# A change to a kernel

A Trainium2 kernel in raw Bass. Each change is traced through the code before it is run; then its result is given, and at the end why.

## The inputs

From the reference program:

~~~python
D_MODEL = 1024
BATCH = 1
SEQ = 512
DEPTH = 1
HEAD_DIM = 64
N_ATTN_HEADS = 8
ATTN_WIDTH = N_ATTN_HEADS * HEAD_DIM
N_CONV_GROUPS = 8
CONV_WIDTH = D_MODEL - ATTN_WIDTH
CONV_K = 3
IN_WIDTH = 3 * ATTN_WIDTH + 3 * CONV_WIDTH
DILATED_BRANCHES = ((128, 1), (512, 4), (2048, 16))
MAX_HALF = max(w // 2 for w, _ in DILATED_BRANCHES)
Q_BLOCK = 128
N_EXPERTS = 32
TOP_K = 4
D_FF = D_MODEL
SWIGLU_ALPHA = 1.702
SWIGLU_LIMIT = 7.0
EXPERT_BLOCK = 256
RMS_EPS = 1e-5
NEG_INF = -1e30
kernel_name = "hybrid_dilated_attn_shortconv_moe_encoder"
_drawn_inputs = setup_inputs
def setup_inputs(seed: int = 0) -> dict:
    key = jax.random.key(seed)
    ks = jax.random.split(key, 16)
    f32 = jnp.float32
    def gain(k, n):
        return jnp.ones((DEPTH, n), f32) + 0.02 * jax.random.normal(k, (DEPTH, n), f32)
    return {
        "x": jax.random.normal(ks[0], (BATCH, SEQ, D_MODEL), f32),
        "mix_norm_g": gain(ks[1], D_MODEL),
        "w_in": jax.random.normal(ks[2], (DEPTH, D_MODEL, IN_WIDTH), f32) * D_MODEL ** -0.5,
        "conv_w": jax.random.normal(ks[3], (DEPTH, CONV_K, CONV_WIDTH), f32) * CONV_K ** -0.5,
        "attn_out_norm_g": gain(ks[4], ATTN_WIDTH),
        "conv_out_norm_g": gain(ks[5], CONV_WIDTH),
        "w_out": jax.random.normal(ks[6], (DEPTH, D_MODEL, D_MODEL), f32) * D_MODEL ** -0.5,
        "ffn_norm_g": gain(ks[7], D_MODEL),
        "w_router": jax.random.normal(ks[8], (DEPTH, D_MODEL, N_EXPERTS), f32) * D_MODEL ** -0.5,
        "b_router": 0.01 * jax.random.normal(ks[9], (DEPTH, N_EXPERTS), f32),
        "w_gate_up": jax.random.normal(ks[10], (DEPTH, N_EXPERTS, D_MODEL, 2 * D_FF), f32) * D_MODEL ** -0.5,
        "b_gate_up": 0.01 * jax.random.normal(ks[11], (DEPTH, N_EXPERTS, 2 * D_FF), f32),
        "w_down": jax.random.normal(ks[12], (DEPTH, N_EXPERTS, D_FF, D_MODEL), f32) * D_FF ** -0.5,
        "b_down": 0.01 * jax.random.normal(ks[13], (DEPTH, N_EXPERTS, D_MODEL), f32),
        "final_norm_g": jnp.ones((D_MODEL,), f32) + 0.02 * jax.random.normal(ks[14], (D_MODEL,), f32),
    }
def setup_inputs(seed=0):
    import zlib
    import numpy as np
    out = dict(_drawn_inputs(seed))
    spreads = {}
    factors = {'b_gate_up': 8.0, 'b_down': 8.0, 'final_norm_g': 2.873}
    for name, (base, spread) in spreads.items():
        noise = np.random.default_rng([zlib.crc32(name.encode()), seed]).standard_normal(out[name].shape)
        drawn = base * np.exp(spread * noise) if base else spread * noise
        out[name] = __import__('jax').numpy.asarray(drawn.astype(out[name].dtype))
    for name, factor in factors.items():
        out[name] = (out[name] * factor).astype(out[name].dtype)
    return out
~~~

## The kernel

This version passes the check below. Parts that the changes do not touch are left out, as marked.

~~~python
from contextlib import ExitStack
import math
import concourse.bass as bass
from concourse import mybir
P = 128
F32 = mybir.dt.float32
F32R = mybir.dt.float32r
I32 = mybir.dt.int32
U32 = mybir.dt.uint32
ALU = mybir.AluOpType
ACT = mybir.ActivationFunctionType
AX = mybir.AxisListType
SEQ, D_MODEL = 512, 1024
TT = SEQ // P
KD = D_MODEL // P
HEADS, HEAD_DIM = 8, 64
AW = HEADS * HEAD_DIM
CW = D_MODEL - AW
NA, NC_ = AW // P, CW // P
BRANCHES = ((128, 1), (512, 4), (2048, 16))
E, TOPK = 32, 4
D_FF = D_MODEL
EPS = 1e-5
# ... lines 24 to 30 stand in the diff
ROWS = E * SEQ
NONE = 65535
MASKED = -1e30
def front_chunks():
# ... lines 35 to 43 left out
def build(nc, x, mix_norm_g, w_in, conv_w, attn_out_norm_g, conv_out_norm_g, w_out, ffn_norm_g,
          w_router, b_router, w_gate_up, b_gate_up, w_down, b_down, final_norm_g, out):
    chunks = front_chunks()
    N_IN = len(chunks)
    N_FRONT = N_IN + D_MODEL // (2 * P)
    tiles_of = [TT if c[0] == "v" else 2 for c in chunks]
# ... lines 50 to 56 stand in the diff
    def sem(name):
        return ctx.enter_context(nc.semaphore(name))
    def overlay(offset, *tensors):
        with ExitStack() as c:
            if offset:
                c.enter_context(nc.sbuf_tensor(f"before_{tensors[0][0]}", [P, offset // 4], F32))
            got = [c.enter_context(nc.sbuf_tensor(n, s, d)) for n, s, d in tensors]
        return got if len(got) > 1 else got[0]
    with ctx:
        raw01 = sb("raw01", [P, RAW_FRONT, CHUNK])
        hi01 = sb("hi01", [P, SPLIT_FRONT, CHUNK], F32R)
        lo01 = sb("lo01", [P, SPLIT_FRONT, CHUNK], F32R)
# ... lines 69 to 77 left out
        ss_f, std_f, rstd_f = (stats[:, 52 + TT * i:56 + TT * i] for i in range(3))
# ... lines 79 to 88 left out
        scatter_list = sb("scatter_list", [P, 4], U32)
        extra_sb = sb("extra_sb", [P, 1], I32)
        g_ffn_row = sb("g_ffn_row", [P, D_MODEL])
        w_r = sb("w_r", [P, KD, E])
        b_r = sb("b_r", [P, E])
        K, W = 1024, 896
        merged = overlay(0, ("merged", [P, KD, SEQ], F32))
        x_scaled = overlay(0, ("x_scaled", [P, TT, D_MODEL], F32))
        xnT_hi, xnT_lo = overlay(16 * K, ("xnT_hi", [P, KD, SEQ], F32R), ("xnT_lo", [P, KD, SEQ], F32R))
        qk_hi, qk_lo = overlay(48 * K, ("qk_hi", [P, 2, 2, SEQ], F32R), ("qk_lo", [P, 2, 2, SEQ], F32R))
        v_hi, v_lo = overlay(64 * K, ("v_hi", [P, TT, AW], F32R), ("v_lo", [P, TT, AW], F32R))
        x_sb = overlay(64 * K, ("x_sb", [P, TT, D_MODEL], F32))
        probs, pT_hi, pT_lo = overlay(80 * K, ("probs", [P, TT, SEQ], F32), ("pT_hi", [P, TT, SEQ], F32R),
                                      ("pT_lo", [P, TT, SEQ], F32R))
        diff, step4, step16, seen, seen_b, seen_c = overlay(
            80 * K, ("diff", [P, W], I32), ("step4", [P, W], I32), ("step16", [P, W], I32),
            ("seen", [P, W], F32), ("seen_b", [P, W], F32), ("seen_c", [P, W], F32))
        absd, log_m, bias_h, gb_sb, gc_sb, u_sb, z_sb, sq_sb, tap = overlay(
            104 * K, ("absd", [P, W], F32), ("log_m", [P, W], F32), ("bias_h", [P, W], F32),
            ("gb_sb", [P, SEQ], F32), ("gc_sb", [P, SEQ], F32), ("u_sb", [P, 2, SEQ], F32),
            ("z_sb", [P, SEQ + 2], F32), ("sq_sb", [P, 2, SEQ], F32), ("tap", [P, SEQ], F32))
        mT_hi, mT_lo = overlay(16 * K, ("mT_hi", [P, KD, SEQ], F32R), ("mT_lo", [P, KD, SEQ], F32R))
        x1 = overlay(48 * K, ("x1", [P, TT, D_MODEL], F32))
        x1T = overlay(64 * K, ("x1T", [P, KD, SEQ], F32))
        xn = overlay(32 * K, ("xn", [P, TT, D_MODEL], F32))
        b_raw_gu = overlay(80 * K, ("b_raw_gu", [2 * E, 2 * D_FF], F32))
        sq_x1, b_raw_dn = overlay(126 * K, ("sq_x1", [P, D_MODEL], F32), ("b_raw_dn", [2 * E, D_FF], F32))
        pick, iota_n = overlay(28 * K, ("pick", [P, TT, P], F32), ("iota_n", [P, P], F32))
        (logits, top_v, top_i, top_f, gexp, gsum, ex_e, chosen, chosen_p, mask, rank, dest_f, dest, entry,
         iota_e, base_e, tok_i, before, cnt_f, empty) = overlay(
            88 * K, ("logits", [P, TT, E], F32), ("top_v", [P, TT, 8], F32), ("top_i", [P, TT, 8], U32),
            ("top_f", [P, TT, TOPK], F32), ("gexp", [P, TT, TOPK], F32), ("gsum", [P, 2, TT], F32),
            ("ex_e", [P, TT, TOPK], F32), ("chosen", [P, TT, TOPK, E], F32),
            ("chosen_p", [P, TT, TOPK, E], F32), ("mask", [P, TT, E], F32), ("rank", [P, TT, E], F32),
            ("dest_f", [P, TT * TOPK], F32), ("dest", [P, TT * TOPK], U32),
# ... lines 124 to 129 stand in the diff
            ("aT_hi", [P, KD, P], F32R), ("aT_lo", [P, KD, P], F32R))
        x_got, gate_in, lin_in, sig_in = overlay(
            32 * K, ("x_got", [P, D_MODEL], F32), ("gate_in", [P, D_FF], F32),
            ("lin_in", [P, D_FF], F32), ("sig_in", [P, D_FF], F32))
        y_out = overlay(64 * K, ("y_out", [P, D_MODEL], F32))
        b_hl, raw2 = overlay(98 * K, ("b_hl", [2 * E, 3 * D_FF], F32R), ("raw2", [P, 2, CHUNK], F32))
        g_fin_row = overlay(80 * K, ("g_fin_row", [P, D_MODEL], F32))
# ... lines 137 to 160 left out
        mix_ready, mix_taken = sem("mix_ready"), sem("mix_taken")
        x1_turned, x1T_act_ready, x1T_dve_ready = sem("x1_turned"), sem("x1T_act_ready"), sem("x1T_dve_ready")
        router_ready = sem("router_ready")
        ss_1_ready, var_1_ready, std_1_ready, rstd_1_ready = (
# ... lines 165 to 171 stand in the diff
        entry_made, entry_ready = sem("entry_made"), sem("entry_ready")
        extra_ready = sem("extra_ready")
        lists_emptied, lists_ready = sem("lists_emptied"), sem("lists_ready")
        b_loaded, b_hi_ready, b_ready = sem("b_loaded"), sem("b_hi_ready"), sem("b_ready")
        w_loaded = [sem(f"w_loaded{i}") for i in range(RAW)]
# ... lines 177 to 181 left out
        sel_dn_ready, sel_dn_used = sem("sel_dn_ready"), sem("sel_dn_used")
        gu_clamped, sig_ready = sem("gu_clamped"), sem("sig_ready")
        lin_gated, act_ready = sem("lin_gated"), sem("act_ready")
        act_turned, aT_hi_ready, aT_lo_ready = sem("act_turned"), sem("aT_hi_ready"), sem("aT_lo_ready")
# ... lines 186 to 202 stand in the diff
            return j * JOB + (2 * GU_CHUNKS + i)
        def last_dn_chunk(j, i):
            return (j * JOB) + (GU_CHUNKS + i)
        GU0 = [i for i in range(GU_CHUNKS)]
# ... lines 207 to 209 left out
        assert JOB % RAW == 0 and JOB % SPLIT == 0
# ... lines 211 to 214 left out
        def fixed(eng, value):
            return value if isinstance(value, int) else eng.snap(eng.to_reg(value))
# ... lines 217 to 222 left out
        def jobs_end(eng):
            eng.wait_ge(extra_ready, 1)
            extra = eng.value_load(extra_sb[0:1, 0:1], min_val=0, max_val=TT - 1)
            return eng.snap(extra * E + E)
        def wait_used(eng, s):
            if s < N_IN:
                eng.wait_ge(proj_ready, first_tile[s + 1])
            elif (s - N_IN) % 2 == 0:
                eng.wait_ge(mix_half_used, (s - N_IN) // 2 + 1)
            else:
                eng.wait_ge(mix_ready, 2 * TT * ((s - N_IN) // 2 + 1))
        def wait_split_slot(eng, m):
            if m == 0:
# ... lines 236 to 243 stand in the diff
            for t in range(TT):
                sp.dma_start(x_sb[:, t, :], x[0, t * P:(t + 1) * P, :]).then_inc(x_loaded[t], 16)
            w_in_v = w_in[0].rearrange("(k p) n -> p k n", p=P)
            for s in range(N_FRONT):
                if s >= RAW_FRONT:
                    sp.wait_ge(front_hi, s - RAW_FRONT + 1)
                    sp.wait_ge(front_lo, s - RAW_FRONT + 1)
                slot = raw01[:, s % RAW_FRONT, :]
                for n in range(2):
# ... lines 253 to 256 left out
                    else:
                        c = 2 * (s - N_IN) + n
                        src, dst = w_out[0, c * P:(c + 1) * P, :], slot[:, n * D_MODEL:(n + 1) * D_MODEL]
                    sp.dma_start(dst, src).then_inc(front_loaded[s % RAW_FRONT], 16)
            def load_gu(e, i, m, slot_no):
                wait_slot(m, slot_no)
                sp.dma_start(raw_slot(slot_no % RAW), w_gate_up[0, e, i * P:(i + 1) * P, :])\
                  .then_inc(w_loaded[slot_no % RAW], 16)
            def load_dn(e, i, m, slot_no):
                wait_slot(m, slot_no)
                sp.dma_start(raw_slot(slot_no % RAW).rearrange("p (i n) -> p i n", i=2),
                             w_down[0, e, 2 * i * P:2 * (i + 1) * P, :].rearrange("(i p) n -> p i n", p=P))\
                  .then_inc(w_loaded[slot_no % RAW], 16)
            def wait_slot(m, slot_no):
                if not isinstance(m, int) or m >= RAW:
                    sp.wait_ge(w_hi_ready, m - (RAW - 1))
                    sp.wait_ge(w_lo_ready, m - (RAW - 1))
                elif m < RAW_FRONT:
                    s = N_IN + m
                    sp.wait_ge(front_hi, s + 1)
                    sp.wait_ge(front_lo, s + 1)
                elif m == RAW_FRONT:
                    sp.wait_ge(conv_ready, NC_)
                    sp.wait_ge(sq_attn_summed, NA)
                    sp.wait_ge(sq_conv_summed, NC_)
                    sp.wait_ge(scores_taken, HEADS * TT)
            def job(j):
                e, before_e = fixed(sp, expert(j)), fixed(sp, expert(j - 1))
# ... lines 285 to 291 left out
            end = jobs_end(sp)
            with sp.Fori(2, end) as j:
                job(j)
            for i in range(DN_CHUNKS):
                load_dn(E - 1, i, last_dn_chunk(end - 1, i), DN_LAST[i])
            sp.wait_ge(b_ready, 1)
            sp.dma_start(g_fin_row[:, :], final_norm_g.partition_broadcast(P)).then_inc(g_fin_loaded, 16)
            stored, used = fixed(sp, end * 16), fixed(sp, end * JOB)
            sp.wait_ge(y_stored, stored)
# ... lines 301 to 315 stand in the diff
            steps = 0
            def made(ins):
                nonlocal steps
                steps += 1
                ins.then_inc(pool_step, 1)
                pool.wait_ge(pool_step, steps)
            pool.iota(diff[:, :], pattern=[[-1, W]], base=(TT - 1) * P, channel_multiplier=1).then_inc(consts_made, 1)
# ... lines 323 to 325 left out
            pool.affine_select(out=ident[:, :], in_=ident[:, :], compare_op=ALU.not_equal, fill=1.0, base=0,
                               pattern=[[-1, P]], channel_multiplier=1).then_inc(consts_made, 1)
            pool.memset(ones[:, :], 1.0).then_inc(consts_made, 1)
            pool.memset(z_sb[:, :], 0.0).then_inc(consts_made, 1)
            made(pool.memset(sel_all[:, :], 0.0))
            for half in range(2):
                made(pool.affine_select(out=sel_all[:, :], in_=sel_all[:, :], compare_op=ALU.not_equal, fill=1.0,
                                        base=-half * E, pattern=[[-1, E]], channel_multiplier=1))
# ... lines 334 to 346 left out
            made(pool.tensor_scalar(seen[:, :], absd[:, :], float(half[0]), None, ALU.is_le))
            for step, reach in ((step4, half[1]), (step16, half[2])):
                made(pool.tensor_scalar(seen_b[:, :], step[:, :], 0, None, ALU.is_equal))
                made(pool.tensor_scalar(seen_c[:, :], absd[:, :], float(reach), None, ALU.is_le))
                made(pool.tensor_tensor(seen_b[:, :], seen_b[:, :], seen_c[:, :], ALU.mult))
                made(pool.tensor_tensor(seen[:, :], seen[:, :], seen_b[:, :], ALU.add))
            inv = HEAD_DIM ** 0.5
            made(pool.tensor_scalar(log_m[:, :], seen[:, :], 0.0, MASKED, ALU.is_equal, ALU.mult))
            for m in range(2, len(BRANCHES) + 1):
                made(pool.tensor_scalar(seen_b[:, :], seen[:, :], float(m), math.log(m) * inv,
                                        ALU.is_equal, ALU.mult))
                made(pool.tensor_tensor(log_m[:, :], log_m[:, :], seen_b[:, :], ALU.add))
            def bias(h):
# ... lines 360 to 362 left out
                made(pool.tensor_scalar(bias_h[:, :], absd[:, :], -slope * HEAD_DIM ** 0.5, None, ALU.mult))
                pool.tensor_tensor(bias_h[:, :], bias_h[:, :], log_m[:, :], ALU.add).then_inc(bias_ready, 1)
            def convolve(c):
                dst = merged[:, NA + c, :]
                pool.wait_ge(proj_taken, conv_tile(CONV_DONE[c]) + 1)
                made(pool.tensor_tensor(z_sb[:, 1:SEQ + 1], gc_sb[:, :], u_sb[:, c % 2, :], ALU.mult))
                made(pool.tensor_scalar(dst, z_sb[:, 0:SEQ], conv_c[:, 0, c:c + 1], None, ALU.mult))
                for i in (1, 2):
                    made(pool.tensor_scalar(tap[:, :], z_sb[:, i:SEQ + i], conv_c[:, i, c:c + 1], None, ALU.mult))
                    made(pool.tensor_tensor(dst, dst, tap[:, :], ALU.add))
                pool.tensor_tensor(dst, dst, gb_sb[:, :], ALU.mult).then_inc(conv_ready, 1)
# ... lines 374 to 382 left out
            for t in range(TT):
                pool.dma_start(x1[:, t, :], x[0, t * P:(t + 1) * P, :]).then_inc(x_again, 16)
            pool.wait_ge(heads_ready, HEADS)
            made(pool.memset(empty[:, :], NONE))
            pool.dma_start(lists.rearrange("(p r) c -> p (r c)", p=P), empty[:, :]).then_inc(lists_emptied, 16)
            pool.iota(iota_e[:, :], pattern=[[1, E]], base=0, channel_multiplier=0,
                      allow_small_or_imprecise_dtypes=True).then_inc(consts_made, 1)
            pool.iota(base_e[:, :], pattern=[[SEQ, E]], base=0, channel_multiplier=0,
                      allow_small_or_imprecise_dtypes=True).then_inc(consts_made, 1)
            made(pool.memset(before[:, :], 1.0))
# ... lines 393 to 408 stand in the diff
            for n in range(TT * TOPK):
                pool.indirect_dma_start(out=lists, out_offset=bass.IndirectOffsetOnAxis(ap=dest[:, n:n + 1], axis=0),
                                        in_=entry[:, n, :], in_offset=None, bounds_check=last_place,
                                        oob_is_err=False).then_inc(lists_ready, 16)
            pool.wait_ge(lists_ready, 16 * TT * TOPK)
# ... lines 414 to 416 left out
            def list_row(j):
                return fixed(pool, expert(j) * SEQ + round_(j) * P)
            def load_list(dst, row, done):
                pool.dma_start(dst[:, :], lists[bass.ds(row, P), :]).then_inc(done, 16)
            def gather(j):
                row, lists_, turns = list_row(j), fixed(pool, j * 16), fixed(pool, j * 2)
                if not (isinstance(j, int) and j == 1):
                    pool.wait_ge(x_gathered, j * 16 - 16)
                load_list(gather_list, row, gather_list_loaded)
                pool.wait_ge(x_got_cleared, 1)
                pool.wait_ge(gather_list_loaded, lists_)
                pool.wait_ge(got_turned, turns)
                pool.indirect_dma_start(out=x_got[:, :], out_offset=None, in_=xn_rows,
                                        in_offset=bass.IndirectOffsetOnAxis(ap=gather_list[:, 0:1], axis=0),
# ... lines 431 to 442 stand in the diff
                    pool.wait_ge(y_stored, j * 16)
                load_list(scatter_list, row, scatter_list_loaded)
            gather(1)
# ... lines 446 to 451 left out
            end = jobs_end(pool)
            with pool.Fori(2, end) as j:
                job(j)
            scatter(end - 2)
            load_scatter_list(end - 1)
            scatter(end - 1)
            pool.wait_ge(y_stored, end * 16)
            pool.wait_ge(x_gathered, end * 16)
        @block.scalar
        def _(act):
            act.dma_start(g_mix[:, :], mix_norm_g[0].rearrange("(k p) -> p k", p=P),
                          allow_slow_non_contiguous=True).then_inc(g_mix_loaded, 16)
            for t in range(TT):
                act.wait_ge(x_loaded[t], 16)
                act.activation(x_scaled[:, t, :], x_sb[:, t, :], ACT.Square, accum_out=ss_x[:, t:t + 1])\
# ... lines 467 to 470 left out
            for t in range(TT):
                act.activation(x_scaled[:, t, :], x_sb[:, t, :], ACT.Copy, scale=rstd_x[:, t:t + 1])\
                   .then_inc(x_scaled_ready, 1)
            def split_front(s):
                act.wait_ge(front_loaded[s % RAW_FRONT], 32 * (s // RAW_FRONT + 1))
                if s >= SPLIT_FRONT:
                    wait_used(act, s - SPLIT_FRONT)
                act.activation(hi01[:, s % SPLIT_FRONT, :], raw01[:, s % RAW_FRONT, :], ACT.Copy)\
# ... lines 479 to 481 left out
            for k in range(KD):
                act.wait_ge(xT_turned, k + 1)
                act.activation(xnT_hi[:, k, :], bank[k][:, :], ACT.Copy, scale=g_mix[:, k:k + 1])\
                   .then_inc(xnT_hi_ready, 1)
            split_front(1)
            def take(s, n):
                i, kind = first_tile[s] + n, chunks[s][0]
                if kind == "conv":
                    return
                act.wait_ge(proj_ready, i + 1)
                if kind == "v":
# ... lines 493 to 495 left out
                act.activation(dst, src, ACT.Copy).then_inc(proj_hi_ready, 1)
# ... lines 497 to 500 left out
            def take_head(h):
                half = slice(HEAD_DIM * (h % 2), HEAD_DIM * (h % 2) + HEAD_DIM)
                act.wait_ge(heads_ready, h + 1)
                act.activation(merged[half, h // 2, :], bank[6][half, :], ACT.Copy).then_inc(heads_taken, 1)
                if h % 2:
# ... lines 506 to 508 left out
                    act.activation(sq_sb[:, 0, :], merged[:, h // 2, :], ACT.Square).then_inc(sq_attn_ready, 1)
            def square_conv(c):
# ... lines 511 to 513 left out
                act.activation(sq_sb[:, 1, :], merged[:, NA + c, :], ACT.Square).then_inc(sq_conv_ready, 1)
            for h in range(HEADS):
# ... lines 516 to 520 left out
                for t in range(TT):
                    act.activation(probs[:, t, :], probs[:, t, :], ACT.Exp, bias=neg_max[:, h * TT + t:h * TT + t + 1],
                                   scale=HEAD_DIM ** -0.5, accum_out=den[:, h * TT + t:h * TT + t + 1])\
# ... lines 524 to 527 left out
                for c in range(TT):
                    act.wait_ge(probs_turned, h * TT + c + 1)
                    act.activation(pT_hi[:, c, :], bank[4 + c % 2][:, :], ACT.Copy).then_inc(pT_hi_ready, 1)
# ... lines 531 to 536 left out
            def split(m, slot_no, loads):
                act.wait_ge(w_loaded[slot_no % RAW], loads * 16)
                if isinstance(m, int) and m < SPLIT:
                    wait_split_slot(act, m)
                else:
                    act.wait_ge(w_used, m - (SPLIT - 1))
                act.activation(hi_slot(slot_no % SPLIT), raw_slot(slot_no % RAW), ACT.Copy).then_inc(w_hi_ready, 1)
            wait_used(act, N_IN - 1)
            act.wait_ge(params_loaded, 16 * 9)
            def split_merged(k):
                if k >= NA:
                    act.wait_ge(conv_ready, k - NA + 1)
                act.activation(mT_hi[:, k, :], merged[:, k, :], ACT.Copy, scale=g_merge[:, k:k + 1])\
# ... lines 550 to 566 left out
            act.activation(b_hl[:, 0:2 * D_FF], b_raw_gu[:, :], ACT.Copy).then_inc(b_hi_ready, 1)
            act.activation(b_hl[:, 2 * D_FF:3 * D_FF], b_raw_dn[:, :], ACT.Copy).then_inc(b_hi_ready, 1)
            split_front(N_IN + 3)
            split(0, 0, 1)
# ... lines 571 to 576 stand in the diff
                   .then_inc(ss_1_ready, 1)
            def take_x1T(t):
                act.wait_ge(x1_turned, 2 * t + 1)
                act.activation(x1T[:, 0:TT, t * P:(t + 1) * P],
                               bank[2 * t][:, :].rearrange("p (k n) -> p k n", k=TT), ACT.Copy)\
# ... lines 582 to 593 left out
            for t in range(TT):
                act.activation(xn[:, t, :], x1[:, t, :], ACT.Copy, scale=rstd_1[:, t:t + 1]).then_inc(xn_scaled, 1)
            split(2, 2, 1)
            act.wait_ge(gate_shift_ready, 1)
            act.activation(gexp[:, :, :], gexp[:, :, :], ACT.Exp).then_inc(gate_exp_ready, 1)
# ... lines 599 to 604 left out
            def gu(j, i):
                split(gu_chunk(j, i), GU[i], loads_of(j - 1, GU[i]))
            def dn(j, i):
                split(dn_chunk(j, i), DN[i], loads_of(j, DN[i]))
            def loads_of(jobs, slot_no):
                return jobs * (JOB // RAW) + (slot_no // RAW + 1)
            def turned(j, hi, bank_ready, hi_ready):
                for g in range(2):
                    act.wait_ge(bank_ready, j * 2 + (g + 1))
                    act.activation(hi[:, g * TT:(g + 1) * TT, :].rearrange("p k n -> p (k n)"), bank[6 + g][:, :],
                                   ACT.Copy).then_inc(hi_ready, 1)
            def sigmoid(j):
# ... lines 617 to 619 left out
                act.activation(sig_in[:, :], gate_in[:, :], ACT.Sigmoid, scale=ALPHA).then_inc(sig_ready, 1)
            def take_y(j):
                act.wait_ge(scatter_list_loaded, j * 16 + 16)
                for g in range(2):
# ... lines 624 to 632 stand in the diff
            def job(j, first=False):
                gu(j, 0)
                if first:
                    turned(1, xT_hi, got_turned, xT_hi_ready)
# ... lines 637 to 650 left out
            end = jobs_end(act)
            with act.Fori(2, end) as j:
                job(j)
            last = end - 1
            sigmoid(last)
            take_y(end - 2)
            split(last_dn_chunk(last, 0), DN_LAST[0], loads_of(last, DN_LAST[0]))
            turned(last, aT_hi, act_turned, aT_hi_ready)
            for i in range(1, DN_CHUNKS):
                split(last_dn_chunk(last, i), DN_LAST[i], loads_of(last, DN_LAST[i]))
            act.wait_ge(scatter_list_loaded, end * 16)
# ... lines 662 to 681 stand in the diff
            def did(ins):
                nonlocal steps
                steps += 1
                ins.then_inc(dve_step, 1)
                dve.wait_ge(dve_step, steps)
# ... lines 687 to 691 left out
            did(dve.tensor_copy(absd[:, :], diff[:, :]))
            dve.scalar_tensor_tensor(absd[:, :], absd[:, :], -1.0, absd[:, :], ALU.mult, ALU.max)\
               .then_inc(bits_ready, 1)
            dve.wait_ge(ss_x_ready, TT)
            dve.tensor_scalar(std_x, ss_x, 1.0 / D_MODEL, EPS, ALU.mult, ALU.add).then_inc(var_x_ready, 1)
            dve.wait_ge(std_x_ready, 1)
            dve.reciprocal(rstd_x, std_x).then_inc(rstd_x_ready, 1)
            def split_front(s):
                dve.wait_ge(front_hi, s + 1)
                dve.wait_ge(front_loaded[s % RAW_FRONT], 32 * (s // RAW_FRONT + 1))
                if s >= SPLIT_FRONT:
                    wait_used(dve, s - SPLIT_FRONT)
                dve.tensor_tensor(lo01[:, s % SPLIT_FRONT, :], raw01[:, s % RAW_FRONT, :],
                                  hi01[:, s % SPLIT_FRONT, :], ALU.subtract).then_inc(front_lo, 1)
            split_front(0)
            dve.wait_ge(g_mix_loaded, 16)
            for k in range(KD):
                dve.wait_ge(xnT_hi_ready, k + 1)
                dve.scalar_tensor_tensor(xnT_lo[:, k, :], bank[k][:, :], g_mix[:, k:k + 1], xnT_hi[:, k, :],
                                         ALU.mult, ALU.subtract).then_inc(xnT_lo_ready, 1)
            split_front(1)
            def take(s, n):
                i, kind = first_tile[s] + n, chunks[s][0]
                if kind == "conv":
# ... lines 716 to 724 left out
                if kind == "v":
# ... lines 726 to 735 left out
            for h in range(HEADS):
# ... lines 737 to 740 left out
                for t in range(TT):
                    dve.wait_ge(scores_ready, h * TT + t + 1)
                    shift = (TT - 1 - t) * P
                    dve.tensor_tensor_reduce(probs[:, t, :], bank[2 + t % 2][:, :], bias_h[:, shift:shift + SEQ],
                                             1.0, -3.0e38, ALU.add, ALU.max, max_s[:, h * TT + t:h * TT + t + 1])\
# ... lines 746 to 748 left out
                dve.tensor_scalar(neg_max[:, cols], max_s[:, cols], -HEAD_DIM ** -0.5, None, ALU.mult)\
# ... lines 750 to 754 left out
                did(dve.reciprocal(rden[:, cols], den[:, cols]))
                for t in range(TT):
                    dve.tensor_scalar(probs[:, t, :], probs[:, t, :], rden[:, h * TT + t:h * TT + t + 1], None,
                                      ALU.mult).then_inc(probs_ready, 1)
# ... lines 759 to 767 left out
            def split(m, slot_no):
                dve.wait_ge(w_hi_ready, m + 1)
                if isinstance(m, int) and m < SPLIT:
                    wait_split_slot(dve, m)
                else:
                    dve.wait_ge(w_used, m - (SPLIT - 1))
                dve.tensor_tensor(lo_slot(slot_no % SPLIT), raw_slot(slot_no % RAW), hi_slot(slot_no % SPLIT),
                                  ALU.subtract).then_inc(w_lo_ready, 1)
            def select(dst, j, ready, used):
                column = sel_all[:, bass.ds(fixed(dve, expert(j)), 1)].to_broadcast([2 * E, P])
                if not (isinstance(j, int) and j == 0):
                    dve.wait_ge(used, j)
                dve.tensor_scalar(dst[:, :], column, 1.0, None, ALU.mult).then_inc(ready, 1)
# ... lines 781 to 786 left out
            def split_merged(k):
                dve.wait_ge(mT_hi_ready, k + 1)
                dve.scalar_tensor_tensor(mT_lo[:, k, :], merged[:, k, :], g_merge[:, k:k + 1], mT_hi[:, k, :],
                                         ALU.mult, ALU.subtract).then_inc(mT_lo_ready, 1)
# ... lines 791 to 797 left out
            dve.tensor_reduce(ss_g, bank[7][:, 0:TT * KD].rearrange("p (t g k) -> p t g k", t=TT, g=2),
                                  AX.X, ALU.add).then_inc(sums_taken, 1)
            dve.wait_ge(sums_taken, 1)
            dve.tensor_scalar(std_g, ss_g, 1.0 / AW, EPS, ALU.mult, ALU.add).then_inc(var_g_ready, 1)
            dve.wait_ge(std_g_ready, 1)
            did(dve.reciprocal(rstd_g, std_g))
            split_front(N_IN + 2)
            dve.wait_ge(x_again, 16 * TT)
            for t in range(TT):
                for n in range(2):
                    dve.wait_ge(mix_ready, 2 * t + n + 1)
                    dst = x1[:, t, n * 512:(n + 1) * 512]
                    dve.scalar_tensor_tensor(dst, bank[2 * t + n][:, :], rstd_g[:, 2 * t:2 * t + 1], dst,
                                             ALU.mult, ALU.add).then_inc(mix_taken, 1)
            split_front(N_IN + 3)
            split(0, 0)
            for k in range(KD):
                ins = dve.tensor_scalar(w_r[:, k, :], w_r[:, k, :], g_ffn[:, k:k + 1], None, ALU.mult)
            ins.then_inc(w_r_ready, 1)
            dve.wait_ge(b_hi_ready, 2)
            for raw, cols in ((b_raw_gu, slice(0, 2 * D_FF)), (b_raw_dn, slice(2 * D_FF, 3 * D_FF))):
                ins = dve.tensor_tensor(b_hl[E:2 * E, cols], raw[E:2 * E, :], b_hl[E:2 * E, cols], ALU.subtract)
            ins.then_inc(b_ready, 1)
            def add_conv(t):
                for n in range(2):
                    dve.wait_ge(mix_ready, 2 * TT + 2 * t + n + 1)
                    dve.wait_ge(mix_taken, 2 * TT)
                    dst = x1[:, t, n * 512:(n + 1) * 512]
                    dve.scalar_tensor_tensor(dst, bank[2 * t + n][:, :], rstd_g[:, 2 * t + 1:2 * t + 2], dst,
                                             ALU.mult, ALU.add).then_inc(mix_taken, 1)
            def take_x1T(t):
                dve.wait_ge(x1_turned, 2 * t + 2)
# ... lines 830 to 835 stand in the diff
            take_x1T(1)
            add_conv(3)
            take_x1T(2)
            take_x1T(3)
            dve.wait_ge(ss_1_ready, TT)
            dve.tensor_scalar(std_1, ss_1, 1.0 / D_MODEL, EPS, ALU.mult, ALU.add).then_inc(var_1_ready, 1)
# ... lines 842 to 845 left out
            for t in range(TT):
                dve.wait_ge(router_ready, t + 1)
                did(dve.scalar_tensor_tensor(logits[:, t, :], bank[2 * t][:, 0:E], rstd_1[:, t:t + 1], b_r[:, :],
                                             ALU.mult, ALU.add))
                did(dve.max(top_v[:, t, :], logits[:, t, :]))
                did(dve.max_index(top_i[:, t, :], top_v[:, t, :], logits[:, t, :]))
                did(dve.tensor_copy(top_f[:, t, :], top_i[:, t, 0:TOPK]))
                did(dve.tensor_tensor(chosen[:, t, :, :], iota_e[:, :].unsqueeze(1).to_broadcast([P, TOPK, E]),
                                      top_f[:, t, :].unsqueeze(2).to_broadcast([P, TOPK, E]), ALU.is_equal))
                dve.tensor_reduce(mask[:, t, :], chosen[:, t, :, :].rearrange("p k e -> p e k"), AX.X, ALU.add)\
# ... lines 856 to 864 stand in the diff
                                  base_e[:, :].unsqueeze(1).to_broadcast([P, TT, E]), ALU.add))
            dve.wait_ge(iota_n_made, 1)
# ... lines 867 to 872 stand in the diff
            did(dve.tensor_reduce(dest_f[:, :], chosen_p[:, :, :, :].rearrange("p t k e -> p (t k) e"), AX.X, ALU.add))
            did(dve.tensor_copy(dest[:, :], dest_f[:, :]))
            dve.wait_ge(gate_exp_ready, 1)
            did(dve.tensor_reduce(gsum[:, 0, :], gexp[:, :, :], AX.X, ALU.add))
# ... lines 877 to 890 stand in the diff
            for r in range(2, TT):
                did(dve.scalar_tensor_tensor(cnt_f[:, 1:2], cnt_f[:, 0:1], float(r * P), cnt_f[:, 1:2],
                                             ALU.is_gt, ALU.add))
            dve.tensor_copy(extra_sb[:, :], cnt_f[:, 1:2]).then_inc(extra_ready, 1)
            def gu(j, i):
                split(gu_chunk(j, i), GU[i])
            def dn(j, i):
                split(dn_chunk(j, i), DN[i])
# ... lines 899 to 909 left out
            def gate(j):
                dve.wait_ge(gu_clamped, j * 2 + 2)
                dve.scalar_tensor_tensor(lin_in[:, :], lin_in[:, :], 1.0, gate_in[:, :], ALU.add, ALU.mult)\
# ... lines 913 to 915 left out
                dve.tensor_tensor(lin_in[:, :], lin_in[:, :], sig_in[:, :], ALU.mult).then_inc(act_ready, 1)
            for i in range(SPLIT, GU_CHUNKS):
                split(i, i)
                if i == SPLIT:
# ... lines 920 to 942 left out
            end = jobs_end(dve)
            with dve.Fori(2, end) as j:
                job(j)
            last = end - 1
            select(sel_dn, last, sel_dn_ready, sel_dn_used)
            gate(last)
            split(last_dn_chunk(last, 0), DN_LAST[0])
# ... lines 950 to 977 stand in the diff
                pe.matmul(dst, a_hi, b_hi, start=start, stop=False)
                pe.matmul(dst, a_hi, b_lo, start=False, stop=False)
                return pe.matmul(dst, a_lo, b_hi, start=False, stop=stop)
# ... lines 981 to 987 left out
            def project(s, n, first=0, last=KD):
# ... lines 989 to 993 left out
                hi = hi01[:, s % 2, :].rearrange("p (k n) -> p k n", k=KD)
                lo = lo01[:, s % 2, :].rearrange("p (k n) -> p k n", k=KD)
# ... lines 996 to 1062 left out
            def turn_x1(t):
                pe.wait_ge(mix_taken, 2 * TT + 2 * t + 2)
                for g in range(2):
                    for k in range(TT):
                        ins = pe.transpose(bank[2 * t + g][:, k * P:(k + 1) * P],
                                           x1[:, t, (g * TT + k) * P:(g * TT + k + 1) * P], ident[:, :])
# ... lines 1069 to 1106 left out
            pe.wait_ge(w_r_ready, 1)
# ... lines 1108 to 1163 left out
            def bias_dn(j):
                pe.wait_ge(y_ready, j)
# ... lines 1166 to 1201 left out
            end = jobs_end(pe)
# ... lines 1203 to 1205 left out
            pe.wait_ge(xT_lo_ready, end * 2 + 2)
            turn_act(last)
            bias_dn(last)
            pe.wait_ge(aT_lo_ready, end * 2)
# ... lines 1210 to 1231 left out
~~~

## The check

Each version is built for the chip and then run in the instruction-level simulator with its race detector on. The run must end, and the outputs must be finite and agree with the reference within bounds. A version can fail by a data race, a semaphore race, a deadlock, NaN or inf, wrong values, a read of memory that it has not written, or a refusal by the build. The simulator fills memory that was never written with NaN and refuses most reads of bytes that still belong to an earlier tile.

## Change 1, to the kernel above

~~~diff
--- before.py
+++ after.py
@@ -24,7 +24,7 @@
 LIMIT, ALPHA = 7.0, 1.702
 CHUNK = 2048
 RAW_FRONT, SPLIT_FRONT = 4, 2
-RAW, SPLIT = 6, 3
+RAW, SPLIT = 6, 4
 GU_CHUNKS = D_MODEL // P
 DN_CHUNKS = D_FF // (2 * P)
 JOB = GU_CHUNKS + DN_CHUNKS
@@ -50,7 +50,7 @@
     first_tile = [sum(tiles_of[:i]) for i in range(N_IN + 1)]
     xn_rows = nc.dram_tensor("xn_rows", (SEQ, D_MODEL), F32, kind="Internal").ap()
     lists = nc.dram_tensor("lists", (ROWS, 4), U32, kind="Internal").ap()
-    y_rows = nc.dram_tensor("y_rows", (SEQ * TOPK, D_MODEL), F32, kind="Internal").ap()
+    sum_rows = nc.dram_tensor("sum_rows", (SEQ, D_MODEL), F32, kind="Internal").ap()
     ctx = ExitStack()
     def sb(name, shape, dt=F32):
         return ctx.enter_context(nc.sbuf_tensor(name, shape, dt))
@@ -124,6 +124,7 @@
             ("entry", [P, TT * TOPK, 4], U32), ("iota_e", [P, E], F32), ("base_e", [P, E], F32),
             ("tok_i", [P, 2, TT * TOPK], I32), ("before", [P, P], F32), ("cnt_f", [P, 4], F32),
             ("empty", [P, ROWS // P * 4], U32))
+        hi3, lo3 = overlay(48 * K, ("hi3", [P, CHUNK], F32R), ("lo3", [P, CHUNK], F32R))
         hi2, lo2 = overlay(0, ("hi2", [P, CHUNK], F32R), ("lo2", [P, CHUNK], F32R))
         xT_hi, xT_lo, aT_hi, aT_lo = overlay(
             16 * K, ("xT_hi", [P, KD, P], F32R), ("xT_lo", [P, KD, P], F32R),
@@ -165,7 +166,7 @@
             sem("ss_1_ready"), sem("var_1_ready"), sem("std_1_ready"), sem("rstd_1_ready"))
         xn_scaled, xn_dve_ready, xn_pool_ready, xn_stored = (
             sem("xn_scaled"), sem("xn_dve_ready"), sem("xn_pool_ready"), sem("xn_stored"))
-        w_r_ready = sem("w_r_ready")
+        w_r_ready, x1_stored = sem("w_r_ready"), sem("x1_stored")
         gate_shift_ready, gate_exp_ready = sem("gate_shift_ready"), sem("gate_exp_ready")
         mask_ready, rank_ready, counts_ready = sem("mask_ready"), sem("rank_ready"), sem("counts_ready")
         iota_n_made, pick_ready = sem("iota_n_made"), sem("pick_ready")
@@ -186,17 +187,15 @@
         y_half_ready, y_ready = sem("y_half_ready"), sem("y_ready")
         scatter_list_loaded, y_stored = sem("scatter_list_loaded"), sem("y_stored")
         g_fin_loaded = sem("g_fin_loaded")
-        y_loaded = [sem(f"y_loaded{i}") for i in range(2)]
-        y_added, ss_f_ready, var_f_ready, std_f_ready = (
-            sem("y_added"), sem("ss_f_ready"), sem("var_f_ready"), sem("std_f_ready"))
-        rstd_f_ready, out_scaled, out_ready, out_stored = (
-            sem("rstd_f_ready"), sem("out_scaled"), sem("out_ready"), sem("out_stored"))
+        sum_loaded = [sem(f"sum_loaded{t}") for t in range(TT)]
+        ss_f_ready, var_f_ready, std_f_ready = sem("ss_f_ready"), sem("var_f_ready"), sem("std_f_ready")
+        rstd_f_ready, out_ready, out_stored = sem("rstd_f_ready"), sem("out_ready"), sem("out_stored")
         def raw_slot(m):
             return raw01[:, m, :] if m < RAW_FRONT else raw2[:, m - RAW_FRONT, :]
         def hi_slot(m):
-            return hi01[:, m - 1, :] if m else hi2[:, :]
+            return [hi2[:, :], hi01[:, 0, :], hi01[:, 1, :], hi3[:, :]][m]
         def lo_slot(m):
-            return lo01[:, m - 1, :] if m else lo2[:, :]
+            return [lo2[:, :], lo01[:, 0, :], lo01[:, 1, :], lo3[:, :]][m]
         def gu_chunk(j, i):
             return i if isinstance(j, int) and j == 0 else (j - 1) * JOB + (GU_CHUNKS + i)
         def dn_chunk(j, i):
@@ -236,8 +235,11 @@
                 eng.wait_ge(mT_hi_ready, KD)
                 eng.wait_ge(mT_lo_ready, KD)
                 eng.wait_ge(sq_conv_ready, NC_)
+            elif m < SPLIT - 1:
+                wait_used(eng, N_FRONT - SPLIT_FRONT + m - 1)
             else:
-                wait_used(eng, N_FRONT - SPLIT + m)
+                eng.wait_ge(x1_stored, 16 * TT)
+                eng.wait_ge(xn_scaled, TT)
         block = ctx.enter_context(nc.Block())
         @block.sync
         def _(sp):
@@ -301,15 +303,10 @@
             sp.wait_ge(w_hi_ready, used)
             sp.wait_ge(w_lo_ready, used)
             for t in range(TT):
-                if t >= 2:
-                    sp.wait_ge(y_added, t - 1)
-                b = t % 2
-                sp.dma_start(raw01[:, 2 * b:2 * b + 2, :].rearrange("p a n -> p (a n)"),
-                             y_rows[t * P * TOPK:(t + 1) * P * TOPK, :].rearrange("(p k) n -> p (k n)", k=TOPK))\
-                  .then_inc(y_loaded[b], 16)
+                sp.dma_start(raw01[:, t, 0:D_MODEL], sum_rows[t * P:(t + 1) * P, :]).then_inc(sum_loaded[t], 16)
             for t in range(TT):
                 sp.wait_ge(out_ready, t + 1)
-                sp.dma_start(out[0, t * P:(t + 1) * P, :], x1[:, t, :]).then_inc(out_stored, 16)
+                sp.dma_start(out[0, t * P:(t + 1) * P, :], raw01[:, t, 0:D_MODEL]).then_inc(out_stored, 16)
             sp.wait_ge(out_stored, 16 * TT)
         @block.gpsimd
         def _(pool):
@@ -393,16 +390,15 @@
             pool.affine_select(out=before[:, :], in_=before[:, :], compare_op=ALU.is_gt, fill=0.0, base=0,
                                pattern=[[1, P]], channel_multiplier=-1).then_inc(consts_made, 1)
             made(pool.memset(entry[:, :, :], 0))
-            made(pool.iota(entry[:, :, 0].bitcast(I32), pattern=[[P, TT], [0, TOPK]], base=0, channel_multiplier=1))
-            pool.iota(entry[:, :, 1].bitcast(I32), pattern=[[P * TOPK, TT], [1, TOPK]], base=0,
-                      channel_multiplier=TOPK).then_inc(entry_made, 1)
+            pool.iota(entry[:, :, 0].bitcast(I32), pattern=[[P, TT], [0, TOPK]], base=0, channel_multiplier=1)\
+                .then_inc(entry_made, 1)
             wait_used(pool, N_FRONT - 1)
             pool.iota(iota_n[:, :], pattern=[[1, P]], base=0, channel_multiplier=0,
                       allow_small_or_imprecise_dtypes=True).then_inc(iota_n_made, 1)
             for t in range(2, TT):
                 pool.wait_ge(xn_scaled, t + 1)
                 pool.tensor_tensor(xn[:, t, :], xn[:, t, :], g_ffn_row[:, :], ALU.mult).then_inc(xn_pool_ready, 1)
-            last_place, last_row, last_token = pool.to_reg(ROWS - 1), pool.to_reg(SEQ * TOPK - 1), pool.to_reg(SEQ - 1)
+            last_place, last_token = pool.to_reg(ROWS - 1), pool.to_reg(SEQ - 1)
             pool.wait_ge(lists_emptied, 16)
             pool.wait_ge(entry_made, 1)
             pool.wait_ge(entry_ready, 1)
@@ -431,12 +427,14 @@
                                         bounds_check=last_token, oob_is_err=False).then_inc(x_gathered, 16)
             def scatter(j):
                 done = fixed(pool, j + 1)
+                pool.wait_ge(x1_stored, 16 * TT)
                 pool.wait_ge(lists_ready, 16 * TT * TOPK)
                 pool.wait_ge(y_half_ready, done)
                 pool.wait_ge(y_ready, done)
-                pool.indirect_dma_start(out=y_rows, in_=y_out[:, :], in_offset=None,
-                                        out_offset=bass.IndirectOffsetOnAxis(ap=scatter_list[:, 1:2], axis=0),
-                                        bounds_check=last_row, oob_is_err=False).then_inc(y_stored, 16)
+                pool.indirect_dma_start(out=sum_rows, in_=y_out[:, :], in_offset=None,
+                                        out_offset=bass.IndirectOffsetOnAxis(ap=scatter_list[:, 0:1], axis=0),
+                                        bounds_check=last_token, oob_is_err=False,
+                                        compute_op=ALU.add).then_inc(y_stored, 16)
             def load_scatter_list(j):
                 row = list_row(j)
                 if not (isinstance(j, int) and j == 0):
@@ -571,6 +569,7 @@
             split(1, 1, 1)
             def square_x1(t):
                 act.wait_ge(mix_taken, TT * 2 + 2 * t + 2)
+                act.dma_start(sum_rows[t * P:(t + 1) * P, :], x1[:, t, :]).then_inc(x1_stored, 16)
                 if t:
                     act.wait_ge(ss_1_ready, t)
                 act.activation(sq_x1[:, :], x1[:, t, :], ACT.Square, accum_out=ss_1[:, t:t + 1])\
@@ -624,9 +623,10 @@
                     if g == 0:
                         act.wait_ge(w_used, y_chunks(j))
                     act.activation(y_out[:, g * 512:(g + 1) * 512], bank[4 + g][:, :], ACT.Copy,
-                                   scale=scatter_list[:, 2:3].bitcast(F32)).then_inc(y_half_ready if g == 0 else y_ready, 1)
+                                   scale=scatter_list[:, 1:2].bitcast(F32)).then_inc(y_half_ready if g == 0 else y_ready, 1)
             def y_chunks(j):
                 return j * JOB + (2 * GU_CHUNKS + DN_CHUNKS)
+            split(3, 3, 1)
             turned(0, xT_hi, got_turned, xT_hi_ready)
             for i in range(SPLIT, GU_CHUNKS):
                 split(i, i, i // RAW + 1)
@@ -662,20 +662,17 @@
             act.wait_ge(y_stored, end * 16 - 16)
             act.wait_ge(w_used, end * JOB)
             act.activation(y_out[:, 0:512], bank[4][:, :], ACT.Copy,
-                           scale=scatter_list[:, 2:3].bitcast(F32)).then_inc(y_half_ready, 1)
+                           scale=scatter_list[:, 1:2].bitcast(F32)).then_inc(y_half_ready, 1)
             act.activation(y_out[:, 512:1024], bank[5][:, :], ACT.Copy,
-                           scale=scatter_list[:, 2:3].bitcast(F32)).then_inc(y_ready, 1)
-            for t in range(TT):
-                act.wait_ge(y_added, t + 1)
-                if t == 0:
-                    act.wait_ge(y_stored, end * 16)
-                else:
+                           scale=scatter_list[:, 1:2].bitcast(F32)).then_inc(y_ready, 1)
+            for t in range(TT):
+                act.wait_ge(sum_loaded[t], 16)
+                if t:
                     act.wait_ge(ss_f_ready, t)
-                act.activation(y_out[:, :], x1[:, t, :], ACT.Square, accum_out=ss_f[:, t:t + 1]).then_inc(ss_f_ready, 1)
+                act.activation(y_out[:, :], raw01[:, t, 0:D_MODEL], ACT.Square, accum_out=ss_f[:, t:t + 1])\
+                   .then_inc(ss_f_ready, 1)
                 act.wait_ge(var_f_ready, t + 1)
                 act.activation(std_f[:, t:t + 1], std_f[:, t:t + 1], ACT.Sqrt).then_inc(std_f_ready, 1)
-                act.wait_ge(rstd_f_ready, t + 1)
-                act.activation(x1[:, t, :], x1[:, t, :], ACT.Copy, scale=rstd_f[:, t:t + 1]).then_inc(out_scaled, 1)
         @block.vector
         def _(dve):
             steps = 0
@@ -830,6 +827,7 @@
                 dve.tensor_copy(x1T[:, TT:KD, t * P:(t + 1) * P],
                                 bank[2 * t + 1][:, :].rearrange("p (k n) -> p k n", k=TT)).then_inc(x1T_dve_ready, 1)
             add_conv(0)
+            split(1, 1)
             add_conv(1)
             take_x1T(0)
             add_conv(2)
@@ -856,9 +854,10 @@
                    .then_inc(mask_ready, 1)
             dve.tensor_tensor(gexp[:, :, :], top_v[:, :, 0:TOPK], top_v[:, :, 0:1].to_broadcast([P, TT, TOPK]),
                               ALU.subtract).then_inc(gate_shift_ready, 1)
-            for t in range(2):
+            def gain_xn(t):
                 dve.wait_ge(xn_scaled, t + 1)
                 dve.tensor_tensor(xn[:, t, :], xn[:, t, :], g_ffn_row[:, :], ALU.mult).then_inc(xn_dve_ready, 1)
+            gain_xn(0)
             dve.wait_ge(rank_ready, 1)
             dve.wait_ge(mask_ready, TT)
             did(dve.tensor_tensor(rank[:, :, :], bank[1][:, 0:TT * E].rearrange("p (t e) -> p t e", t=TT),
@@ -867,6 +866,7 @@
             for t in range(TT):
                 dve.tensor_scalar(pick[:, t, :], iota_n[:, :], rank[:, t, 0:1], mask[:, t, 0:1],
                                   ALU.is_equal, ALU.mult).then_inc(pick_ready, 1)
+            gain_xn(1)
             for t in range(TT):
                 did(dve.tensor_tensor(chosen_p[:, t, :, :], chosen[:, t, :, :],
                                       rank[:, t, :].unsqueeze(1).to_broadcast([P, TOPK, E]), ALU.mult))
@@ -877,14 +877,14 @@
             did(dve.reciprocal(gsum[:, 1, :], gsum[:, 0, :]))
             dve.wait_ge(entry_made, 1)
             for t in range(TT):
-                ins = dve.tensor_scalar(entry[:, t * TOPK:(t + 1) * TOPK, 2].bitcast(F32), gexp[:, t, :],
+                ins = dve.tensor_scalar(entry[:, t * TOPK:(t + 1) * TOPK, 1].bitcast(F32), gexp[:, t, :],
                                         gsum[:, 1, t:t + 1], None, ALU.mult)
             ins.then_inc(entry_ready, 1)
             dve.wait_ge(pool_step, 6)
             select(sel_gu, 0, sel_gu_ready, sel_gu_used)
-            split(1, 1)
             split(2, 2)
             turned(0, xT_hi, xT_lo, xT_hi_ready, xT_lo_ready)
+            split(3, 3)
             dve.wait_ge(counts_ready, 1)
             did(dve.tensor_reduce(cnt_f[:, 0:1], bank[5][:, 0:E], AX.X, ALU.max))
             did(dve.tensor_scalar(cnt_f[:, 1:2], cnt_f[:, 0:1], float(P), None, ALU.is_gt))
@@ -950,28 +950,17 @@
             turned(last, aT_hi, aT_lo, aT_hi_ready, aT_lo_ready)
             for i in range(1, DN_CHUNKS):
                 split(last_dn_chunk(last, i), DN_LAST[i])
-            def scale(t):
+            dve.wait_ge(g_fin_loaded, 16)
+            for t in range(TT):
                 dve.wait_ge(ss_f_ready, t + 1)
                 dve.tensor_scalar(std_f[:, t:t + 1], ss_f[:, t:t + 1], 1.0 / D_MODEL, EPS, ALU.mult, ALU.add)\
                    .then_inc(var_f_ready, 1)
                 dve.wait_ge(std_f_ready, t + 1)
                 dve.reciprocal(rstd_f[:, t:t + 1], std_f[:, t:t + 1]).then_inc(rstd_f_ready, 1)
-            def gain(t):
-                dve.wait_ge(out_scaled, t + 1)
-                dve.tensor_tensor(x1[:, t, :], x1[:, t, :], g_fin_row[:, :], ALU.mult).then_inc(out_ready, 1)
-            dve.wait_ge(g_fin_loaded, 16)
-            for t in range(TT):
-                dve.wait_ge(y_loaded[t % 2], 16 * (t // 2 + 1))
-                for k in range(TOPK):
-                    row = raw01[:, 2 * (t % 2) + k // 2, (k % 2) * D_MODEL:(k % 2 + 1) * D_MODEL]
-                    ins = dve.tensor_tensor(x1[:, t, :], x1[:, t, :], row, ALU.add)
-                    if k < TOPK - 1:
-                        did(ins)
-                ins.then_inc(y_added, 1)
-                if t:
-                    gain(t - 1)
-                scale(t)
-            gain(TT - 1)
+                dve.wait_ge(rstd_f_ready, t + 1)
+                row = raw01[:, t, 0:D_MODEL]
+                dve.scalar_tensor_tensor(row, row, rstd_f[:, t:t + 1], g_fin_row[:, :], ALU.mult, ALU.mult)\
+                   .then_inc(out_ready, 1)
         @block.tensor
         def _(pe):
             def product(dst, a_hi, a_lo, b_hi, b_lo, start, stop):
~~~

### Trace

1. Hunks in order.
- `SPLIT` goes 3 to 4. It sets the split slots, the `w_used` waits and `range(SPLIT, GU_CHUNKS)`.
- DRAM `y_rows` (2048 rows) becomes `sum_rows` (512 rows).
- New `hi3, lo3` at 48K.
- Semaphores: `x1_stored` and four `sum_loaded` are added; `y_loaded` (2), `y_added` and `out_scaled` go.
- `hi_slot`/`lo_slot` become four-entry lists.
- `wait_split_slot` gains an `m == 3` case.
- SP's tail loads `sum_rows` into `raw01[:, t, 0:D_MODEL]` and stores `out` from there.
- `entry` column 1 (row number) is dropped; the weight moves from column 2 to 1.
- The scatter becomes an accumulating DMA by token.
- ACT stores x1 in `square_x1`, runs `split(3, 3, 1)`, and has a shorter tail.
- DVE moves `split(1, 1)`, divides `gain_xn`, adds `split(3, 3)`, and fuses its tail.

2. Slot arithmetic. JOB = 8 + 4 = 12, so `assert JOB % RAW == 0 and JOB % SPLIT == 0` holds for 6 and 4. Chunk 4 takes split slot 0 and waits `w_used >= 4 - 3 = 1`, meaning chunk 0 is used; chunk 11 takes slot 3 and waits 8, meaning chunk 7 is used. A middle trip advances chunk and slot by 12, a whole number of turns. The lists GU, DN and DN_LAST are left out. Their visible use for the split slots is `slot_no % SPLIT`, through the same slot functions.

3. Early slots. For m = 1 the new expression is `N_FRONT - 2 + 1 - 1` = N_FRONT - 2, and the old one was N_FRONT - 3 + 1, the same. For m = 2 both give N_FRONT - 1. Slots 1 and 2 still name `hi01[:, 0]` and `hi01[:, 1]`. IN_WIDTH 3072 in chunks of 256 columns suggests N_IN = 12, which is even, so chunk N_IN + 2 used `hi01[:, 0]`, which m = 1 reuses after that chunk.

4. Do hi3/lo3 collide with live bytes? Each is 2048 x 4 = 8 KiB: hi3 covers 48–56K and lo3 56–64K. x1 covers 48–64K, so hi3 lies on x1 rows t = 0, 1 and lo3 on t = 2, 3. Neighbours: xn and x_got..sig_in end at 48K, and x1T and y_out begin at 64K. Only x1 conflicts.

5. x1's accessors against the new writers. `x1_stored >= 64` covers the four ACT-queue DMA reads. It is a full total, so the warning about intermediate counts of a shared DMA semaphore in the Trainium skill's DMA page does not bite. `xn_scaled >= 4` covers ACT's own scaled reads. The squares come before them, since rstd_1 needs `ss_1_ready >= TT`.
PE's transposes are named in neither wait. Does anything order them? ACT's `take_x1T(t)` waits `x1_turned >= 2*t + 1`, which is 7 at t = 3 and so covers all of t = 0, 1 (hi3's bytes). DVE waits `2*t + 2` = 8 before `split(3, 3)`, which covers lo3's bytes. Matmuls complete in order, so the counts name the right transposes. DVE's `add_conv` writes precede the squares through `mix_taken`. This closes.

6. Was x1 needed later? The former readers at the tail (the add, the square, the scaling, the gain, the out store) are all replaced in the diff. No printed line reads x1 after `xn_scaled`.

7. ACT's new store: `act.wait_ge(mix_taken, TT * 2 + 2 * t + 2)` stands before it: 10 at t = 0, 16 at t = 3. First 8 increments come from the attention pass, then two per `add_conv`. The DMA therefore reads finished rows, and the square beside it only reads. All 512 rows of `sum_rows` get written.

8. The accumulating scatter. Accumulation is legal from GpSimd. Two hazards are in the Trainium skill's DMA page: repeated indices within one DMA, and an accumulate beside another access to the same bytes.
Repeats: one list row block belongs to one expert, and a token picks an expert at most once, so tokens differ. Unused rows hold 65535, above `last_token` = 511, and are dropped with `oob_is_err=False`.
Overlap: `load_scatter_list(j)` waits `y_stored >= j * 16` before loading, and scatter j must follow that load. At the tail: `scatter(end - 2)`, `load_scatter_list(end - 1)` (waits (end-1)*16), `scatter(end - 1)`. The steady body is left out, but ACT makes y of job j only after `scatter_list_loaded >= j*16 + 16`, and the scatter waits `y_ready` j + 1; so scatter j follows scatter j-1's completion. The first scatter waits `x1_stored` 64. Closed.

9. Columns. `entry` is zeroed through `made`, then column 0 receives tokens with P, TT and TOPK strides, and `entry_made` rises once. DVE waits `entry_made >= 1` before writing column 1. ACT reads `scatter_list[:, 1:2].bitcast(F32)` in both places. Unused rows carry 65535's bits as a scale, a tiny finite value, and their output is dropped. `pool.wait_ge(entry_made, 1)` still matches. One `made` is removed; `steps` recounts itself, and `dve.wait_ge(pool_step, 6)` names far earlier steps.

10. DVE `split(1, 1)` after `add_conv(0)`: can it lock? It needs `w_hi_ready >= 2`, from ACT's split(1), which stands before `square_x1`; and `mix_half_used >= 2`, from PE's second mix pass. `add_conv(0)` has already waited `mix_ready` 10. That pass needs banks freed by the first eight `mix_taken`, raised earlier. The loop body on PE is left out, but nothing printed ties this half to `add_conv(1)`. Raw slot 1 waits only on front splits already done.

11. `gain_xn(1)` after the picks: between them DVE waits rank, mask and `iota_n_made`. Pool issues iota_n before its own xn work, and `rank` rests on masks, not on xn. Two `xn_dve_ready` increments remain. No cycle appears.

12. `split(3)`: ACT runs it before `turned(0)`, DVE after. ACT waits w_loaded[3], whose SP load needs `front_hi`/`front_lo` N_IN + 4, both raised earlier, and the x1 waits, which need nothing from job 0. DVE then finds `w_hi_ready` 4. The `if i == SPLIT:` body on DVE moves from i = 3 to i = 4, and its lines are left out; chunk 4 needs `w_used` 1, which needs chunk 0 and xT, both ready before.

13. Tail. SP waits `y_stored` end*16 and both split counts end*12 before writing raw01, so every split read is finished. Four separate semaphores serve four loads. ACT squares row t after `sum_loaded[t]`; this implies the last scatter has read y_out, so overwriting y_out is ordered without the removed wait. DVE reaches the row through `ss_f_ready`, after ACT's read. The Trainium skill says a same-engine read-after-write of a [P,1] scalar needs a semaphore; `dve.wait_ge(rstd_f_ready, t + 1)` supplies it. In-place operands coincide exactly, and `g_fin_loaded` is waited. SP stores after `out_ready` t + 1. The value is (x1 + weighted experts) * rstd * gain, as before.

14. Weighing: no fault was met. The riskiest access is the write of hi3/lo3 over x1, closed by `eng.wait_ge(x1_stored, 16 * TT)` and `eng.wait_ge(xn_scaled, TT)` with the `x1_turned` waits; next is the accumulate, closed by `pool.wait_ge(y_stored, j * 16)`. Residual doubt lies in left-out slot lists and loop bodies. The forecast is a pass.

Verdict before the run: it passes the check (chance of passing: 82 in 100).

### Result

The version passed the check.

## Why change 1 passed

A near version read memory that it had not written, or went out of bounds:

~~~text
RuntimeError: Attempt to read data for sbuf tensor hi3 (id: 103) accessed memory that's potentially conflicting with
  - x1 (line 63, 
~~~

From that version to this one:

~~~diff
--- before.py
+++ after.py
@@ -627,4 +627,5 @@
             def y_chunks(j):
                 return j * JOB + (2 * GU_CHUNKS + DN_CHUNKS)
+            split(3, 3, 1)
             turned(0, xT_hi, got_turned, xT_hi_ready)
             for i in range(SPLIT, GU_CHUNKS):
@@ -884,4 +885,5 @@
             split(2, 2)
             turned(0, xT_hi, xT_lo, xT_hi_ready, xT_lo_ready)
+            split(3, 3)
             dve.wait_ge(counts_ready, 1)
             did(dve.tensor_reduce(cnt_f[:, 0:1], bank[5][:, 0:E], AX.X, ALU.max))
~~~

The easiest place to break is chunk 3. With `RAW, SPLIT = 6, 4`, the loops `for i in range(SPLIT, GU_CHUNKS):` start at chunk 4, so the first fill of slot 3 (`hi3`, `lo3`) has to be written out. `split(3, 3, 1)` on the scalar engine and `split(3, 3)` on the vector engine do it.

The near version differs only by lacking those two lines. Its first scalar write to `hi3` would then be chunk 7, which waits `w_used` >= 7 - 3 = 4, that is, after chunk 3 is used. Ready counts carry no chunk number: chunk 4's split would raise `w_lo_ready` to 4, so a consumer of chunk 3 could proceed. The message reports that a read of `hi3` met bytes potentially conflicting with `x1`. The reader is likely TensorE; the message does not name it, and its loop is left out.

The deciding rule comes from the check and the message: most reads of bytes still belonging to an earlier tile are refused. `hi3` and `lo3` at 48–64K lie on `x1`. In this version, `eng.wait_ge(x1_stored, 16 * TT)` and `eng.wait_ge(xn_scaled, TT)` hold the new writes until the stores and scaled reads finish. Chip behaviour of either version: not run.

The trace in hindsight. The forecast was right. Steps 4, 5 and 12 decided it, but step 12 tested the new splits for lock-up and did not say that the loops skip chunk 3, the danger the near version shows.

Step 4 is false in "Only x1 conflicts": `qk_hi` and `qk_lo`, 8 KiB each from 48K, cover the same 48–64K; `x1` replaces them earlier. Step 9 is false in "P, TT and TOPK strides": the pattern `[[P, TT], [0, TOPK]]` has strides P and 0, with TT and TOPK as counts.

Steps 2, 5, 8, 10 and 12 rested partly on left-out lines: the slot lists, the calls of the scalar `take_x1T`, the steady Pool body, TensorE's mix loop and the `if i == SPLIT:` body. The pass settles those doubts for the simulator only.

To carry over. When a rotating buffer gains a slot and the steady loop starts at the slot count, check that each engine filling the slots has an explicit first fill for the new one, and that it waits for the old owner of those bytes.
